# A change to a kernel

A Trainium2 kernel in Tile for eight cores. Each change is traced through the code before it is run; then its result is given, and at the end why.

## The inputs

From the reference program:

~~~python
D_MODEL = 1024
BATCH = 1
SEQ = 128
DEPTH = 2
DEC_BATCH = 1
DEC_SEQ = 512
PAST_LEN = 128
GRID_W = 64
Q_BLOCK = 128
EPS = 1e-6
ROPE_THETA = 10000.0
N_MLA = (DEPTH + 1) // 2
N_GQA = DEPTH // 2
MLA_HEADS = 16
MLA_NOPE = 64
MLA_ROPE = 32
MLA_V = 64
Q_LORA = 384
KV_LORA = 256
KV_DIM = KV_LORA + MLA_ROPE
MLA_SCALE = 1.0 / math.sqrt(MLA_NOPE + MLA_ROPE)
GQA_HEADS = 16
GQA_KV_HEADS = 4
GQA_GROUP = GQA_HEADS // GQA_KV_HEADS
GQA_HEAD_DIM = 64
GQA_SCALE = 1.0 / math.sqrt(GQA_HEAD_DIM)
N_GROUPS = 4
EXPERTS_PER_GROUP = 4
N_EXPERTS = N_GROUPS * EXPERTS_PER_GROUP
TOP_K = 2
EXPERT_FF = 256
kernel_name = "hybrid_mla_gqa_hmoe_diffusion_step"
~~~

The reference program's inputs, by name, type and shape, before any split over the cores:

~~~text
x_prompt: bfloat16 [1, 128, 1024]
x_sample: bfloat16 [1, 512, 1024]
cache_mla: bfloat16 [1, 1, 128, 288]
cache_gqa: bfloat16 [1, 1, 128, 2, 4, 64]
c: bfloat16 [1, 1024]
c_ctx: bfloat16 [1024]
ada_w: bfloat16 [2, 1024, 6144]
ada_b: bfloat16 [2, 6144]
norm_mix: bfloat16 [2, 1024]
norm_ffn: bfloat16 [2, 1024]
mla_w_dq: bfloat16 [1, 1024, 384]
mla_q_norm: bfloat16 [1, 384]
mla_w_uq: bfloat16 [1, 384, 1536]
mla_w_dkv: bfloat16 [1, 1024, 288]
mla_kv_norm: bfloat16 [1, 256]
mla_w_uk: bfloat16 [1, 256, 16, 64]
mla_w_uv: bfloat16 [1, 256, 16, 64]
mla_w_o: bfloat16 [1, 1024, 1024]
gqa_w_qkv: bfloat16 [1, 1024, 1536]
gqa_q_norm: bfloat16 [1, 64]
gqa_k_norm: bfloat16 [1, 64]
gqa_w_o: bfloat16 [1, 1024, 1024]
moe_w_group: bfloat16 [2, 1024, 4]
moe_b_group: bfloat16 [2, 4]
moe_w_expert: bfloat16 [2, 1024, 16]
moe_b_expert: bfloat16 [2, 16]
moe_w_gate: bfloat16 [2, 16, 1024, 256]
moe_w_up: bfloat16 [2, 16, 1024, 256]
moe_w_down: bfloat16 [2, 16, 256, 1024]
final_norm: bfloat16 [1024]
~~~

## The kernel

This version passes the check below. Parts that the changes do not touch are left out, as marked.

~~~python
import numpy as np
import concourse.bass as bass
from concourse import mybir
from concourse.libnrt import ArmIdentity, get_dma_mask_from_physical
from concourse.kernels.custom_comms.mesh import (
    tile_mesh_allgather_device,
    tile_mesh_alltoall_device,
)
ALL = ("core_a", "core_b", "hbm")
RG = [list(range(8))]
BF = mybir.dt.bfloat16
HF = mybir.dt.float16
F32 = mybir.dt.float32
I32 = mybir.dt.int32
ACT = mybir.ActivationFunctionType
ALU = mybir.AluOpType
AX = mybir.AxisListType
EPS = 1e-6
D = 1024
NT = 80
SHIFT, LIMIT = 60.0, 1e30
CAP = 32
def input_shard_spec():
    return {
        "x_prompt": (None, ALL, None),
        "x_sample": (None, ALL, None),
        "cache_gqa": (None, None, None, None, ("core_a", "core_b"), None),
        "mla_w_uq": (None, None, ALL),
        "mla_w_uk": (None, None, ALL, None),
        "mla_w_uv": (None, None, ALL, None),
    }
def rope_tables(rot_dim):
    t = np.arange(512)
    axis_dim = rot_dim // 2
    inv = np.power(np.float32(10000.0), -np.arange(0, axis_dim, 2, dtype=np.float32) / np.float32(axis_dim))
    ang = np.concatenate([(t // 64).astype(np.float32)[:, None] * inv, (t % 64).astype(np.float32)[:, None] * inv], axis=-1)
    ang = np.repeat(ang.T, 2, axis=0)
    return np.cos(ang).astype(np.float32), np.sin(ang).astype(np.float32)
def kernel(tc, ins, outs):
    nc = tc.nc
    import ml_dtypes
    SYNC = mybir.DependencyInfo(mybir.DependencyClass.Sync, mybir.DependencyReason.DATA)
    NOSYNC = mybir.DependencyInfo(mybir.DependencyClass.NoSync, mybir.DependencyReason.DATA)
    def after(insts, dep, info=SYNC):
        for i in insts if isinstance(insts, list) else [insts]:
            tc.add_manual_dep(i.ins, dep.ins.name, info, reason="order")
    SM = 1.0 / float(np.sqrt(96.0))
    c_m, s_m = rope_tables(32)
    c_g, s_g = rope_tables(64)
    mla_q = np.concatenate([c_m, c_m, s_m, s_m], axis=0)
    mla_k = np.zeros((8, 64, NT), np.float32)
    mla_k[:, 0:32, 0:16] = 1.0
    for r in range(8):
        mla_k[r, 0:32, 16:80] = c_m[:, 64 * r:64 * r + 64]
        mla_k[r, 32:64, 16:80] = s_m[:, 64 * r:64 * r + 64]
    gqa_cs = np.zeros((8, 128, 2, NT), np.float32)
    gqa_cs[:, :, 0, 0:16] = 1.0
    for r in range(8):
        gqa_cs[r, :, 0, 16:80] = np.concatenate([c_g, c_g], 0)[:, 64 * r:64 * r + 64]
        gqa_cs[r, :, 1, 16:80] = np.concatenate([s_g, s_g], 0)[:, 64 * r:64 * r + 64]
    cst = np.zeros((128, 512), np.float32)
    cst[:, 0:128] = np.eye(128)
    cst[0:64, 128:192] = 1.0
    cst[64:128, 192:256] = 1.0
    cst[0:NT, 256:256 + NT] = np.triu(np.ones((NT, NT)))
    csth_np = np.zeros((128, 384), np.float32)
    csth_np[:, 0:128] = np.eye(128)
    for i in range(64):
        csth_np[2 * i + 1, 128 + 2 * i] = -1.0
        csth_np[2 * i, 128 + 2 * i + 1] = 1.0
        csth_np[2 * i + 1, 256 + 2 * i] = csth_np[2 * i, 256 + 2 * i + 1] = 1.0
    mla_q_d = nc.inline_tensor(mla_q, name="ropemlaq")
    mla_k_d = nc.inline_tensor(mla_k, name="ropemlak")
    gqa_cs_d = nc.inline_tensor(gqa_cs.astype(np.float16), name="ropegqa")
    cst_d = nc.inline_tensor(cst.astype(ml_dtypes.bfloat16), name="consts")
    iota_d = nc.inline_tensor(np.repeat(np.repeat(np.arange(1, CAP + 1), 16)[None], NT, 0).astype(ml_dtypes.bfloat16), name="slots")
    csth_d = nc.inline_tensor(csth_np.astype(np.float16), name="constsh")
    with (
        tc.tile_pool(name="w", bufs=1) as wp,
        tc.tile_pool(name="s", bufs=1) as sp,
        tc.tile_pool(name="tmp", bufs=2) as tp,
        tc.tile_pool(name="psa", bufs=2, space=bass.MemoryType.PSUM) as psa,
        tc.tile_pool(name="psb", bufs=4, space=bass.MemoryType.PSUM) as psb,
    ):
        def pA():
            return psa.tile([128, 2, 512], F32, name="pa", tag="a")
        def pB(shape=(128, 512), dtype=F32):
            return psb.tile(list(shape), dtype, name="pb", tag="b")
        ld = nc.sync.dma_start
        pid = nc.sync.partition_id()
        vec = wp.tile([128, 128], BF, name="vec")
        vab = wp.tile([96, 128], BF, name="vab")
        cstt = wp.tile([128, 384], BF, name="cstt")
        iota = wp.tile([NT, CAP * 16], BF, name="iota")
        csth = wp.tile([128, 384], HF, name="csth")
        xin = wp.tile([NT, D], BF, name="xin")
        rows = lambda a: a.rearrange("(c p) n -> p c n", p=128)
        ld(out=vec[0:8, :], in_=ins["c_ctx"].rearrange("(c p) -> c p", p=128))
        ld(out=vec[8:16, :], in_=ins["c"][0].rearrange("(c p) -> c p", p=128))
        ld(out=cstt[:, 0:256], in_=cst_d[:, 0:256])
        awe, awl = [None, None], [None, None]
        def load_ada_early(l):
            awe[l] = wp.tile([128, 8, 256], BF, name=f"awe{l}", tag="awe")
            return [ld(out=awe[l][:], in_=rows(ins["ada_w"][l])[:, :, bass.ds(pid * 256, 256)])]
        def load_ada_late(l):
            awl[l] = (sp if l else wp).tile([128, 8, 512], BF, name=f"awl{l}", tag="kvA" if l else "awl0")
            return [ld(out=awl[l][:, 4 * i:4 * i + 4, :], in_=rows(ins["ada_w"][l])[:, 4 * i:4 * i + 4, bass.ds(pid * 512 + 2048, 512)]) for i in range(2)]
        ld(out=xin[0:16, :], in_=ins["x_prompt"][0])
        ld(out=xin[16:80, :], in_=ins["x_sample"][0])
        load_ada_early(0)
        ld(out=vab[:], in_=ins["ada_b"].rearrange("l (j p) -> (l j) p", p=128))
        ld(out=vec[16:32, :], in_=ins["norm_mix"].rearrange("l (c p) -> (l c) p", p=128))
        ld(out=vec[56:59, :], in_=ins["mla_q_norm"][0].rearrange("(c p) -> c p", p=128))
        ld(out=vec[59:61, :], in_=ins["mla_kv_norm"][0].rearrange("(c p) -> c p", p=128))
        ld(out=vec[32:48, :], in_=ins["norm_ffn"].rearrange("l (c p) -> (l c) p", p=128))
        g = nc.gpsimd.dma_start
        g(out=vec[48:56, :], in_=ins["final_norm"].rearrange("(c p) -> c p", p=128))
        for h in range(2):
            g(out=vec[61:62, 64 * h:64 * h + 64], in_=ins["gqa_q_norm"][:, :])
            g(out=vec[62:63, 64 * h:64 * h + 64], in_=ins["gqa_k_norm"][:, :])
        wdq = wp.tile([128, 8, 384], BF, name="wdq")
        wdkv = wp.tile([128, 8, 288], BF, name="wdkv")
        ld_wdkv = ld(out=wdkv[:], in_=rows(ins["mla_w_dkv"][0]))
        ld(out=csth[:], in_=csth_d[:])
        ld_wdq = [ld(out=wdq[:, 4 * i:4 * i + 4, :], in_=rows(ins["mla_w_dq"][0])[:, 4 * i:4 * i + 4, :]) for i in range(2)]
        mck = wp.tile([128, NT], F32, name="mck")
        ld(out=mck[64:128, :], in_=mla_k_d[bass.ds(pid, 1)].rearrange("o a b -> (o a) b"))
        wuq = wp.tile([128, 3, 192], BF, name="wuq")
        wuk = wp.tile([128, 2, 128], BF, name="wuk")
        wuv = wp.tile([128, 2, 128], BF, name="wuv")
        cm = wp.tile([128, 288], BF, name="cm")
        mcq = wp.tile([128, 512], F32, name="mcq")
        ld(out=wuq[:], in_=rows(ins["mla_w_uq"][0]))
        ld(out=cm[:], in_=ins["cache_mla"][0, 0])
        ld(out=wuk[:], in_=ins["mla_w_uk"][0].rearrange("(c p) h n -> p c (h n)", p=128))
        ld(out=wuv[:], in_=ins["mla_w_uv"][0].rearrange("(c p) h n -> p c (h n)", p=128))
        ld(out=mcq[:], in_=mla_q_d[:])
        late = []
        wr = wp.tile([128, 2, 8, 20], BF, name="wr")
        rb = wp.tile([1, 2, 20], BF, name="rb")
        def load_router():
            r = [ld(out=cstt[:, 256:384], in_=cst_d[:, 256:384]), ld(out=iota[:], in_=iota_d[:])]
            for l in range(2):
                r.append(ld(out=wr[:, l, :, 0:4], in_=rows(ins["moe_w_group"][l])))
                r.append(ld(out=wr[:, l, :, 4:20], in_=rows(ins["moe_w_expert"][l])))
                r.append(ld(out=rb[:, l, 0:4], in_=ins["moe_b_group"][l:l + 1, :]))
                r.append(ld(out=rb[:, l, 4:20], in_=ins["moe_b_expert"][l:l + 1, :]))
            return r
        wo, wg, wu, wd = [], [], [], []
        def load_wo(l):
            nm = ("mla_w_o", "gqa_w_o")[l]
            wo.append(wp.tile([128, 8, D], BF, name=f"wo{l}", tag="wo"))
            return [ld(out=wo[l][:, 2 * i:2 * i + 2, :], in_=rows(ins[nm][0][256 * i:256 * i + 256, :])) for i in range(4)]
        def expert(nm, l, e):
            return ins[nm][l].rearrange("e (c p) n -> p e c n", p=128)[:, bass.ds(e, 1)].rearrange("p o c n -> p (o c) n")
        def load_moe(l, e):
            if e == 0:
                moe_tiles(l)
            return [
                ld(out=wg[l][:, e], in_=expert("moe_w_gate", l, pid * 2 + e)),
                ld(out=wu[l][:, e], in_=expert("moe_w_up", l, pid * 2 + e)),
            ]
        def moe_tiles(l):
            wg.append(wp.tile([128, 2, 8, 256], BF, name=f"wg{l}", tag="wg"))
            wu.append(wp.tile([128, 2, 8, 256], BF, name=f"wu{l}", tag="wu"))
            wd.append(wp.tile([128, 2, 2, D], BF, name=f"wd{l}", tag="wd"))
        def load_down(l):
            r = []
            for e in range(2):
                r.append(ld(out=wd[l][:, e], in_=expert("moe_w_down", l, pid * 2 + e)))
            return r
        kc = wp.tile([128, 2, 64], BF, name="kc")
        gcs = wp.tile([128, 2, NT], HF, name="gcs")
        wqkv = []
        def load_gqa(i):
            wv = rows(ins["gqa_w_qkv"][0])
            col = 512 * i
            r = []
            tag = ("wqkv", "kvA", "awl0")[i]
            wqkv.append((sp if tag == "kvA" else wp).tile([128, 8, 512], BF, name=f"wqkv{i}", tag=tag))
            for j in range(2):
                r.append(ld(out=wqkv[i][:, 4 * j:4 * j + 4, :], in_=wv[:, 4 * j:4 * j + 4, col:col + 512]))
            if i == 0:
                r.append(ld(out=gcs[:], in_=gqa_cs_d[bass.ds(pid, 1)].rearrange("o p a t -> (o p) a t")))
                r.append(ld(out=kc[:], in_=ins["cache_gqa"][0, 0, :, :, 0, :]))
            return r
        ident = cstt[:, 0:128]
        bones = cstt[:, 128:256]
        identh = csth[:, 0:128]
        perm = csth[:, 128:256]
        swap = csth[:, 256:384]
        wz = wp.tile([128, 512], BF, name="wz")
        nc.vector.memset(wz[:], 0.0)
        def keep_busy(n, dep=None, info=NOSYNC):
            ps = pB()
            for i in range(n):
                m = nc.tensor.matmul(ps[:], lhsT=wz[:, 0:128], rhs=wz[:], start=True, stop=True)
                if dep is not None:
                    after(m, dep, info if i == 0 else NOSYNC)
                dep = m
            return dep
        ones = wp.tile([128, 128], BF, name="ones")
        nc.vector.memset(ones[:], 1.0)
        sd = wp.tile([33, NT], HF, name="sd")
        nc.vector.memset(sd[:], 0.0)
        shp = {}
        for key in ((0, 1), (1, 0), (1, 1)):
            shp[key] = wp.tile([128, 8, 33], HF, name=f"shp{key[0]}{key[1]}")
            nc.gpsimd.memset(shp[key][:], 0.0)
        qT = [sp.tile([128, 640], HF, name=f"qT{h}") for h in range(2)]
        kT = [sp.tile([128, 768], HF, name=f"kT{h}") for h in range(2)]
        for h in range(2):
            nc.vector.memset(qT[h][96:128, :], 0.0)
            nc.vector.memset(kT[h][96:128, :], 1.0)
        qTg = [sp.tile([128, 640], HF, name=f"qg{h}") for h in range(2)]
        kTg = sp.tile([128, 768], HF, name="kg")
        down60 = wp.tile([128, 1], F32, name="down60")
        nc.vector.memset(down60[:], -SHIFT)
        epst = wp.tile([128, 1], F32, name="epst")
        nc.vector.memset(epst[:], EPS)
        last_act = [None]
        def act(out, in_, func, **kw):
            i = nc.scalar.activation(out=out, in_=in_, func=func, **kw)
            last_act[0] = i
            return i
        def table(name):
            i = nc.scalar.preload_act_table_set(name)
            if last_act[0] is not None:
                after(i, last_act[0], NOSYNC)
            last_act[0] = i
            return i
        LNEXP = "natural_log_exp_and_others"
        tb = table("silu_and_others")
        cps = pB((128, 16), BF)
        nc.tensor.transpose(cps[:], vec[0:16, :], ident[0:16, 0:16])
        sT = wp.tile([128, 8, 2], HF, name="sT")
        i = act(sT[:].rearrange("p c v -> p v c"), cps[:].rearrange("p (v c) -> p v c", v=2), ACT.Silu)
        after(i, tb, NOSYNC)
        table(LNEXP)
        def ada_part(aw, nj, l, name, chain=lambda m: None):
            ps = pB((128, nj, 2))
            for j in range(nj):
                for k in range(8):
                    pe = nc.tensor.matmul(ps[:, j, :], lhsT=aw[:, k, 128 * j:128 * j + 128], rhs=sT[:, k, :], start=(k == 0), stop=(k == 7))
                    chain(pe)
            mine = sp.tile([128, nj * 2], F32, name=f"m{name}{l}")
            i = nc.vector.tensor_copy(mine[:], ps[:].rearrange("p j v -> p (j v)"))
            return mine, i, pe
        def ada_gather(mine, nj, l, name):
            every = sp.tile([128, 8, nj * 2], F32, name=f"e{name}{l}")
            tile_mesh_allgather_device(tc, every[:], mine[:], "R p f -> S p R f", replica_groups=RG)
            return every
        early, late_m = [None, None], [None, None]
        def bias_mod(every, nj, l, j0, name, dep=None):
            m = sp.tile([128, 8 * nj, 2], F32, name=f"{name}{l}")
            i = nc.vector.tensor_tensor(out=m[:], in0=every[:].rearrange("p r (j v) -> p (r j) v", v=2), in1=vabt[:, 48 * l + j0:48 * l + j0 + 8 * nj].unsqueeze(2).to_broadcast([128, 8 * nj, 2]), op=ALU.add)
            if dep is not None:
                after(i, dep, NOSYNC)
            return m
        def scale_of(m, j, gcol, name):
            a = sp.tile([128, 8, 2], F32, name=name)
            gg = vt[:, gcol:gcol + 8].unsqueeze(2).to_broadcast([128, 8, 2])
            nc.vector.scalar_tensor_tensor(out=a[:], in0=m[:, j:j + 8, :], scalar=1.0, in1=gg, op0=ALU.add, op1=ALU.mult)
            return a
        keep_busy(4)
        x = sp.tile([128, 8, NT], F32, name="x")
        xps = pB((128, 8, NT), BF)
        for c in range(8):
            nc.tensor.transpose(xps[:, c, :], xin[:, 128 * c:128 * c + 128], ident[0:80, 0:80])
        sq0 = tp.tile([128, 8, NT], BF, name="nmsq")
        act(sq0[:], xps[:], ACT.Square)
        nc.vector.tensor_copy(x[:], xps[:])
        shift, scale, gate = {}, {}, {}
        mn, i_mine, i_pe = ada_part(awe[0], 2, 0, "e")
        ev0 = ada_gather(mn, 2, 0, "e")
        after([ld_wdkv] + ld_wdq, i_mine)
        ss0 = pB((128, NT))
        for c in range(8):
            i_pe = nc.tensor.matmul(ss0[:], lhsT=ones[:], rhs=sq0[:, c, :], start=(c == 0), stop=(c == 7))
        vps = pB((128, 64), BF)
        nc.tensor.transpose(vps[:, 0:63], vec[0:63, :], ident[0:63, 0:63])
        vt = wp.tile([128, 64], F32, name="vt")
        nc.vector.tensor_copy(vt[:, 0:63], vps[:, 0:63])
        vpb = pB((128, 96), BF)
        nc.tensor.transpose(vpb[:], vab[:], ident[0:96, 0:96])
        vabt = wp.tile([128, 96], F32, name="vabt")
        nc.vector.tensor_copy(vabt[:], vpb[:])
        PARTS = ((1, 16, 64), (0, 0, 16))
        def rinv_of(ps_ap, dim, shape, name):
            lnv = tp.tile(shape, F32, name=name + "l")
            act(lnv[:], ps_ap, ACT.Ln, bias=epst[0:shape[0], :], scale=1.0 / dim)
            r = tp.tile(shape, F32, name=name + "r")
            act(r[:], lnv[:], ACT.Exp, scale=-0.5)
            return r
        last_pe = [None]
        def rms_rinv(src, n, dim, name, step=8):
            sq = tp.tile([128, n, NT], BF, name=name + "sq")
            ps = pB((128, NT))
            for c0 in range(0, n, step):
                c1 = min(n, c0 + step)
                act(sq[:, c0:c1, :], src[:, c0:c1, :], ACT.Square)
                for c in range(c0, c1):
                    last_pe[0] = nc.tensor.matmul(ps[:], lhsT=ones[:], rhs=sq[:, c, :], start=(c == 0), stop=(c == n - 1))
            return rinv_of(ps[:], dim, [128, NT], name)
        last_add = [None]
        def scaled(l, i, out):
            for k, o in enumerate(out):
                for v, t0, n in PARTS:
                    m = (nc.vector if n > 16 or i else nc.gpsimd).tensor_tensor(out=o[:, :, t0:t0 + n], in0=x[:, 4 * k:4 * k + 4, t0:t0 + n], in1=scale[l, i][:, 4 * k:4 * k + 4, v:v + 1].to_broadcast([128, 4, n]), op=ALU.mult)
                    if i:
                        after(m, last_add[0], NOSYNC)
        def stats(rows=True, cols=True, between=None):
            sq = tp.tile([128, 8, NT], BF, name="nmsq")
            ps = pB((128, NT)) if rows else None
            pc = pB((80, 1)) if cols else None
            for k in range(2):
                act(sq[:, 4 * k:4 * k + 4, :], x[:, 4 * k:4 * k + 4, :], ACT.Square)
                for c in range(4 * k, 4 * k + 4):
                    if ps is not None:
                        last_pe[0] = nc.tensor.matmul(ps[:], lhsT=ones[:], rhs=sq[:, c, :], start=(c == 0), stop=(c == 7))
                    if cols:
                        last_pe[0] = nc.tensor.matmul(pc[:], lhsT=sq[:, c, :], rhs=ones[:, 0:1], start=(c == 0), stop=(c == 7))
                if k == 0 and between is not None:
                    between()
            rc = rf = None
            if ps is not None:
                lnr = tp.tile([128, NT], F32, name="lnr")
                act(lnr[:], ps[:], ACT.Ln, bias=epst[:], scale=1.0 / D)
            if rows:
                act(sd[0:1, 0:16], lnr[0:1, 0:16], ACT.Exp, scale=0.5)
                act(sd[32:33, 16:80], lnr[32:33, 16:80], ACT.Exp, scale=0.5)
            if cols:
                lnc = tp.tile([80, 1], F32, name="lnc")
                rc = tp.tile([80, 1], F32, name="rc")
                act(lnc[:], pc[:], ACT.Ln, bias=epst[0:80, :], scale=1.0 / D)
                act(rc[:], lnc[:], ACT.Exp, scale=-0.5)
            if ps is not None:
                rf = tp.tile([128, NT], F32, name="rf")
                act(rf[:], lnr[:], ACT.Exp, scale=-0.5)
            sf = None
            if not cols:
                sf = tp.tile([128, NT], HF, name="sf")
                act(sf[:], lnr[:], ACT.Exp, scale=0.5)
            return rc, rf, sf
        shr, swr = {}, {}
        yA = []
        def pad_shift(l, i):
            return nc.vector.tensor_copy(shp[l, i][:, :, 0::32], shift[l, i])
        def moe_rows(l, dep):
            pr = pB((33, 20))
            pin = lambda m: after(m, dep, NOSYNC)
            for c in range(8):
                m = nc.tensor.matmul(pr[:], lhsT=shp[l, 1][:, c, :], rhs=wr[:, l, c, :], start=(c == 0), stop=False)
                pin(m)
            m = nc.tensor.matmul(pr[:], lhsT=ones[0:1, 0:33], rhs=rb[:, l, :], start=False, stop=True)
            pin(m)
            ps = [pB((33, 512)) for _ in range(2)]
            for c in range(8):
                m = nc.tensor.matmul(ps[c // 4][:, 128 * (c % 4):128 * (c % 4) + 128], lhsT=shp[l, 1][:, c, :], rhs=identh, start=True, stop=True)
                pin(m)
            shr[l] = sp.tile([33, 1024], HF, name=f"shr{l}", tag="shr")
            swr[l] = sp.tile([33, 20], HF, name=f"swr{l}", tag="swr")
            nc.vector.tensor_copy(swr[l][:], pr[:])
            def copies():
                for h in range(2):
                    act(shr[l][:, 512 * h:512 * h + 512], ps[h][:], ACT.Copy)
            return copies
        def add_gated(l, i, c0, c1, ap):
            t = tp.tile([128, 8, NT], F32, name="gt", tag="f", bufs=5)
            for v, t0, n in PARTS:
                nc.vector.tensor_tensor(out=t[:, c0:c1, t0:t0 + n], in0=ap[:, :, t0:t0 + n], in1=gate[l, i][:, c0:c1, v:v + 1].to_broadcast([128, c1 - c0, n]), op=ALU.mult)
            last_add[0] = nc.vector.tensor_tensor(out=x[:, c0:c1, :], in0=x[:, c0:c1, :], in1=t[:, c0:c1, :], op=ALU.add)
        def exact(qT, kT, V, rows, on):
            for h in range(2):
                mneg = tp.tile([128, 5], HF, name="mneg", bufs=1)
                for t in range(5):
                    ps = pA().rearrange("p a f -> p (a f)")
                    lt = qT[h][:, 128 * t:128 * t + 128]
                    parts = ((0, 512), (512, 640)) if t < 4 else ((640, 768),)
                    for c0, c1 in parts:
                        nc.tensor.matmul(ps[:, c0 - parts[0][0]:c1 - parts[0][0]], lhsT=lt, rhs=kT[h][:, c0:c1], start=True, stop=True)
                    nc.vector.tensor_reduce(out=mneg[:, t:t + 1], in_=ps[:, 0:parts[-1][1] - parts[0][0]], axis=AX.X, op=ALU.max, negate=True)
                pm = pB((1, 640), HF)
                for t in range(5):
                    nc.tensor.transpose(pm[:, 128 * t:128 * t + 128], mneg[:, t:t + 1], identh)
                nc.vector.tensor_copy(qT[h][rows:rows + 1, :], pm[:])
                po = pB((128, 5, 65))
                for t in range(6):
                    ps = pA()[:, 0, :]
                    w, q0 = (512, 0) if t < 5 else (128, 512)
                    nc.tensor.matmul(ps[:, 0:w], lhsT=kT[h][:, 128 * t:128 * t + 128], rhs=qT[h][:, q0:q0 + w], start=True, stop=True)
                    pT = tp.tile([128, 1024], BF, name="pT", tag="pT", bufs=2)
                    nc.scalar.activation(out=pT[:, 0:w], in_=ps[:, 0:w], func=ACT.Exp)
                    for j in range(w // 128):
                        nc.tensor.matmul(po[:, q0 // 128 + j, :], lhsT=pT[:, 128 * j:128 * j + 128], rhs=V(t, h), start=(t == 0 and j == 0), stop=(t == 5))
                rec = tp.tile([128, 5], F32, name="rec")
                nc.vector.reciprocal(rec[:], po[:, :, 64])
                nc.vector.tensor_tensor(out=on[:, :, h, :], in0=po[:, :, 0:64], in1=rec[:].unsqueeze(2).to_broadcast([128, 5, 64]), op=ALU.mult)
        def attention(l, qT, kT, V, rows, oS, prepare=None, later=None):
            on = tp.tile([128, 5, 2, 64], HF, name="on")
            po, pTs = {}, {}
            prev = [None]
            def chain(m):
                if prev[0] is not None:
                    after(m, prev[0], NOSYNC)
                prev[0] = m
            def busy(n):
                for _ in range(n):
                    chain(nc.tensor.matmul(pd[0][:], lhsT=wz[:, 0:128], rhs=wz[:], start=True, stop=True))
            def weights(h, i):
                ps = pA().rearrange("p a f -> p (a f)")
                w = 0
                for t in (2 * i, 2 * i + 1):
                    n, q0 = (512, 0) if t < 5 else (128, 512)
                    chain(nc.tensor.matmul(ps[:, w:w + n], lhsT=kT[h][:, 128 * t:128 * t + 128], rhs=qT[h][:, q0:q0 + n], start=True, stop=True))
                    w += n
                pTs[h, i] = tp.tile([128, 1024], BF, name="pT", tag="pT", bufs=2)
                for c0, c1 in ((0, 512), (512, w)) if (h, i) == (0, 0) else ((0, w),):
                    act(pTs[h, i][:, c0:c1], ps[:, c0:c1], ACT.Exp, bias=down60[:])
            def values(h, i):
                if i == 0:
                    po[h] = pB((128, 5, 65))
                for t in (2 * i, 2 * i + 1):
                    w, q0 = (512, 0) if t < 5 else (128, 512)
                    for j in range(w // 128):
                        chain(nc.tensor.matmul(po[h][:, q0 // 128 + j, :], lhsT=pTs[h, i][:, 512 * (t % 2) + 128 * j:512 * (t % 2) + 128 * j + 128], rhs=V(t, h), start=(t == 0 and j == 0), stop=(t == 5)))
            def divide(h):
                rec = tp.tile([128, 5], F32, name="rec")
                nc.vector.reciprocal(rec[:], po[h][:, :, 64])
                nc.vector.tensor_tensor(out=on[:, :, h, :], in0=po[h][:, :, 0:64], in1=rec[:].unsqueeze(2).to_broadcast([128, 5, 64]), op=ALU.mult)
            def row_max(h):
                ps = pA().rearrange("p a f -> p (a f)")
                for t in range(5):
                    c0 = 0 if t < 4 else 640
                    chain(nc.tensor.matmul(ps[:, 128 * t:128 * t + 128], lhsT=qT[h][:, 128 * t:128 * t + 128], rhs=kT[h][:, c0:c0 + 128], start=True, stop=True))
                nc.vector.tensor_reduce(out=mneg[:, h, :], in_=ps[:, 0:640].rearrange("p (t k) -> p t k", k=128), axis=AX.X, op=ALU.max, negate=True)
            def bias_row(h):
                pm = pB((1, 640), HF)
                for t in range(5):
                    chain(nc.tensor.transpose(pm[:, 128 * t:128 * t + 128], mneg[:, h, t:t + 1], identh))
                nc.vector.tensor_copy(qT[h][rows:rows + 1, :], pm[:])
            def finish():
                pt = pB((128, 5, 128), HF)
                for t in range(5):
                    pe = nc.tensor.transpose(pt[:, t, :], on[:, t, :, :].rearrange("p h d -> p (h d)"), identh)
                nc.vector.tensor_copy(oS[:, :, 16:80], pt[:, 0:4, :].rearrange("p a (b t) -> p (a b) t", t=64))
                return pe, nc.vector.tensor_copy(oS[:, :, 0:16], pt[:, 4, :].rearrange("p (s t) -> p s t", t=16))
            mneg = tp.tile([128, 2, 5], HF, name="mneg2", bufs=1)
            top = tp.tile([128, 2], F32, name="top", bufs=1)
            over = tp.tile([128, 2], BF, name="over", bufs=1)
            pd = [pB()]
            row_max(0)
            row_max(1)
            busy(1)
            bias_row(0)
            busy(1)
            weights(0, 0)
            if prepare is not None:
                prepare(chain)
            weights(0, 1)
            bias_row(1)
            values(0, 0)
            weights(0, 2)
            pd[0] = pB()
            busy(1)
            values(0, 1)
            weights(1, 0)
            values(0, 2)
            divide(0)
            nc.vector.tensor_reduce(out=top[:, 0:1], in_=po[0][:, :, 64], axis=AX.X, op=ALU.max)
            weights(1, 1)
            values(1, 0)
            weights(1, 2)
            if later is not None:
                later(chain)
            values(1, 1)
            busy(1)
            values(1, 2)
            busy(3)
            nc.vector.tensor_reduce(out=top[:, 1:2], in_=po[1][:, :, 64], axis=AX.X, op=ALU.max)
            nc.vector.tensor_scalar(out=over[:], in0=top[:], scalar1=LIMIT, scalar2=None, op0=ALU.is_gt)
            pf = pB((1, 2))
            chain(nc.tensor.matmul(pf[:], lhsT=ones[:, 0:1], rhs=over[:], start=True, stop=True))
            divide(1)
            flag = sp.tile([1, 1], I32, name=f"flag{l}", tag="flag")
            oR = sp.tile([128, 8, NT], HF, name=f"oR{l}", tag="oR")
            with tc.collective(replica_groups=RG, shared_outs=[oR[:]], sems=1) as cc:
                i = nc.vector.tensor_reduce(out=flag[:], in_=pf[:], axis=AX.X, op=ALU.max)
                for signal in cc.barrier_signals:
                    tc.add_manual_dep(i.ins, signal.name if hasattr(signal, "name") else signal.ins.name, SYNC, reason="order")
                pe, _ = finish()
                last_pe[0] = keep_busy(6, pe)
                beyond = nc.values_load(flag[0:1, 0:1], min_val=0, max_val=128)
                with tc.If(beyond > 0):
                    exact(qT, kT, V, rows, on)
                    finish()
                cc.remote_dma_broadcast_einops(oR[:], oS[:], remote_sem=cc.sems[0], rearrange="R p S t -> S p R t")
                cc.wait_inc(cc.sems[0], 16, acquire=[oR[:]])
            return oR, cc.last_trigger
        def out_proj(l, oR, fill):
            fill()
            for h in range(2):
                ps = pB((128, 4, NT))
                for c in range(4 * h, 4 * h + 4):
                    for s in range(8):
                        mm = nc.tensor.matmul(ps[:, c % 4, :], lhsT=wo[l][:, s, 128 * c:128 * c + 128], rhs=oR[:, s, :], start=(s == 0), stop=(s == 7))
                add_gated(l, 0, 4 * h, 4 * h + 4, ps[:])
            return keep_busy(4 if l else 3, mm)
        def moe(l, during=None, during_route=None, during_send=None, after_y=None, on_return=None, final=None):
            xs = [sp.tile([128, 4, NT], HF, name=f"xsm{l}{k}", tag=f"hm{k}") for k in range(2)]
            scaled(l, 1, xs)
            rc, rf, _ = stats()
            if during_route is not None:
                during_route()
            ps, pta = pB((80, 20)), pA()
            for c in range(8):
                nc.tensor.matmul(ps[:], lhsT=xs[c // 4][:, c % 4, :], rhs=wr[:, l, c, :], start=(c == 0), stop=False)
                pe = nc.tensor.matmul(pta[0:80, c // 4, 128 * (c % 4):128 * (c % 4) + 128], lhsT=xs[c // 4][:, c % 4, :], rhs=identh, start=(c % 4 == 0), stop=False)
            keep_busy(2, pe)
            nc.tensor.matmul(ps[:], lhsT=sd[:], rhs=swr[l][:], start=False, stop=True)
            for h in range(2):
                pe = nc.tensor.matmul(pta[0:80, h, :], lhsT=sd[:], rhs=shr[l][:, 512 * h:512 * h + 512], start=False, stop=True)
            keep_busy(3, pe)
            lg = tp.tile([80, 20], F32, name="lg")
            st = tp.tile([80, 8], F32, name="st")
            m8 = tp.tile([80, 8], F32, name="m8")
            ex = tp.tile([80, 20], F32, name="ex")
            oh = tp.tile([80, 4], F32, name="oh")
            el = tp.tile([80, 16], F32, name="el")
            sel = tp.tile([80, 16], BF, name="sel")
            nc.vector.tensor_scalar(out=lg[:], in0=ps[:], scalar1=rc[:, 0:1], scalar2=None, op0=ALU.mult)
            nc.vector.tensor_reduce(out=st[:, 0:1], in_=lg[:, 0:4], axis=AX.X, op=ALU.max)
            nc.vector.tensor_scalar(out=oh[:], in0=lg[:, 0:4], scalar1=st[:, 0:1], scalar2=1.0, op0=ALU.is_ge, op1=ALU.subtract)
            nc.vector.scalar_tensor_tensor(out=el[:].rearrange("p (g e) -> p g e", e=4), in0=oh[:].unsqueeze(2).to_broadcast([80, 4, 4]), scalar=1e30, in1=lg[:, 4:20].rearrange("p (g e) -> p g e", e=4), op0=ALU.mult, op1=ALU.add)
            nc.vector.max(out=m8[:], in_=el[:])
            nc.vector.tensor_scalar(out=sel[:], in0=el[:], scalar1=m8[:, 1:2], scalar2=None, op0=ALU.is_ge)
            ht = sp.tile([80, 1024], HF, name=f"ht{l}", tag="ht")
            act(ht[:], pta[0:80].rearrange("p a f -> p (a f)"), ACT.Copy, scale=rc[:, 0:1])
            pc = pB((80, 32))
            nc.tensor.matmul(pc[:, 0:16], lhsT=cstt[0:80, 256:336], rhs=sel[:], start=True, stop=True)
            pe = nc.tensor.matmul(pc[0:1, 16:32], lhsT=ones[0:80, 0:1], rhs=sel[:], start=True, stop=True)
            keep_busy(2, pe)
            code = tp.tile([80, 16], BF, name="code")
            nc.vector.tensor_tensor(out=code[:], in0=pc[:, 0:16], in1=sel[:], op=ALU.mult)
            Sx = sp.tile([80, 2, 16, 8, 2], HF, name=f"Sx{l}", tag="Sx")
            nc.vector.tensor_tensor(out=Sx[:].rearrange("p k s r e -> p (k s) (r e)"), in0=iota[:].rearrange("p (f e) -> p f e", e=16), in1=code[:].unsqueeze(1).to_broadcast([80, CAP, 16]), op=ALU.is_equal)
            cnt = sp.tile([1, 17], I32, name=f"cnt{l}", tag="cnt")
            nc.vector.tensor_reduce(out=cnt[:, 16:17], in_=pc[0:1, 16:32], axis=AX.X, op=ALU.max)
            nc.vector.tensor_copy(cnt[:, 0:16], pc[0:1, 16:32])
            hS = [sp.tile([128, 8, 4 * 64], HF, name=f"hS{l}{k}", tag=f"hS{k}") for k in range(2)]
            hR = [sp.tile([128, 8, 4 * 64], HF, name=f"hR{l}{k}", tag=f"hR{k}") for k in range(2)]
# ... lines 552 to 569 left out
            if final is not None:
                yA.extend(wp.tile([80, 8, 512], BF, name=f"yA{k}", tag=("wqkv", "awl0")[k]) for k in range(2))
# ... lines 572 to 580 left out
            cmb = tp.tile([80, 16], F32, name="cmb")
# ... lines 582 to 587 left out
            def gemm(ef, h):
                nonlocal during
                e, f = ef // 2, ef % 2
                for c in range(4 * h, 4 * h + 4):
                    for j, w in ((0, wg), (1, wu)):
                        mm = nc.tensor.matmul(gu[ef][:, j, :], lhsT=w[l][:, e, c, 128 * f:128 * f + 128], rhs=rv[h][:, c % 4, e], start=(c == 0 and j == 0), stop=(c == 7 and j == 1))
                        if during is not None:
                            during(mm)
                            during = None
            for ef in range(4):
                gemm(ef, 0)
            Wx = tp.tile([80, 2, 2, 8, 16], HF, name="Wx", bufs=1)
# ... lines 600 to 606 left out
            U = sp.tile([128, 4, 80], HF, name=f"U{l}", tag="U")
            nc.vector.tensor_copy(U[:], pu[:])
            hid = []
            yS = [sp.tile([128, 2, D], BF, name=f"yS{l}{e}", tag=f"hS{e}") for e in range(2)]
            yR = [sp.tile([128, 2, D], BF, name=f"yR{l}{e}", tag=f"yR{e}") for e in range(2)]
            def hidden(ef):
                sg = tp.tile([128, 256], BF, name="sg")
                sgi = act(sg[:], gu[ef][:, 0, :], ACT.Silu)
                after(sgi, tb, NOSYNC)
                hd = sp.tile([128, 256], BF, name=f"hid{l}{ef}", tag=f"hid{ef}")
                nc.vector.tensor_tensor(out=hd[:], in0=gu[ef][:, 1, :], in1=sg[:], op=ALU.mult)
                hid.append(hd)
            def down(e):
                for k in range(2):
                    for n in range(2):
                        ps = pB()
                        for f in range(2):
                            i_y = nc.tensor.matmul(ps[:], lhsT=hid[2 * e + f][:, 128 * k:128 * k + 128], rhs=wd[l][:, e, f, 512 * n:512 * n + 512], start=(f == 0), stop=(f == 1))
                        if n == 0:
                            nc.vector.tensor_copy(yS[e][:, k, 0:512], ps[:])
                        else:
                            act(yS[e][:, k, 512:1024], ps[:], ACT.Copy)
                return i_y
# ... lines 630 to 660 left out
            if final is not None:
                return px, yp
            rows = qkv_rows(1, mm)
            for h in range(2):
                add_gated(l, 1, 4 * h, 4 * h + 4, px[h])
            return rows
        def overflow(l, xs, rf, code, cmb, cnt):
            v = nc.values_load(cnt[0:1, 16:17], min_val=0, max_val=NT)
            with tc.If(v > CAP):
                wo_ = tp.tile([80, 16], F32, name="ovw", tag="ovw", bufs=1)
                nc.vector.tensor_scalar(out=wo_[:], in0=code[:], scalar1=float(CAP), scalar2=None, op0=ALU.is_gt)
                ovb = tp.tile([80, 16], HF, name="ovb", tag="ovb", bufs=1)
                nc.vector.tensor_tensor(out=ovb[:], in0=wo_[:], in1=cmb[:], op=ALU.mult)
                hm = [tp.tile([128, 4, NT], HF, name=f"ovhm{k}", tag=f"ovhm{k}", bufs=1) for k in range(2)]
# ... lines 675 to 678 left out
                acc = tp.tile([128, 8, NT], F32, name="ovacc", tag="f", bufs=5)
                nc.vector.memset(acc[:], 0.0)
                with tc.For_i(0, 16, 1) as e:
                    g_ = sp.tile([128, 8, 256], BF, name="ovg", tag="hS0")
                    u_ = sp.tile([128, 8, 256], BF, name="ovu", tag="hS1")
                    d_ = sp.tile([128, 2, D], BF, name="ovd", tag="yR0")
# ... lines 685 to 687 left out
                    col = tp.tile([80, 128], HF, name="ovc", tag="ovc", bufs=1)
# ... lines 689 to 691 left out
                    wb = tp.tile([128, NT], F32, name="ovwb", tag="ovwb", bufs=1)
                    nc.vector.tensor_copy(wb[:], pw[:, 0:NT])
                    hd = tp.tile([128, 2, NT], BF, name="ovh", tag="ovh", bufs=1)
                    for f in range(2):
# ... lines 696 to 699 left out
                        sg = tp.tile([128, NT], F32, name="ovs", tag="ovs", bufs=1)
# ... lines 701 to 716 left out
        h0 = sp.tile([128, 8, NT], HF, name="h0")
        r0 = rinv_of(ss0[:], D, [128, NT], "nm")
        xa = tp.tile([128, 8, NT], F32, name="xa", tag="f", bufs=5)
# ... lines 720 to 726 left out
        wkx = wp.tile([128, 8, 128], BF, name="wkx")
# ... lines 728 to 744 left out
        kvm = sp.tile([128, 6, NT], HF, name="kvm")
        nc.gpsimd.memset(kvm[:, 5, :], 0.0)
        t1 = tp.tile([128, NT], F32, name="kr1")
        t2 = tp.tile([128, NT], F32, name="kr2")
# ... lines 749 to 757 left out
        kvA = sp.tile([128, 8, 6 * NT], HF, name="kvA", tag="kvA")
        tile_mesh_allgather_device(tc, kvA[:], kvm[:].rearrange("p j t -> p (j t)"), "R p f -> S p R f", replica_groups=RG)
        kv = kvA[:].rearrange("p r (j t) -> p r j t", t=NT)
        wqg = tp.tile([128, 3, 192], F32, name="wqg", tag="f", bufs=5)
        gq = wp.tile([128, 3], F32, name="gq")
        wqx = wp.tile([128, 3, 2, 128], HF, name="wqx")
# ... lines 764 to 776 left out
        V0 = sp.tile([128, 6, 2, 65], HF, name="V0", tag="V")
# ... lines 778 to 782 left out
        ckT = sp.tile([128, 2, 2, 128], HF, name="ckT")
# ... lines 784 to 807 left out
        t1 = tp.tile([128, 512], HF, name="t1", tag="f", bufs=5)
        t2 = tp.tile([128, 512], HF, name="t2", tag="f", bufs=5)
        for h in range(2):
            act(qT[h][64:96, 512:640], pp[32 * h:32 * h + 32, 1, 0:128], ACT.Copy)
        nc.vector.tensor_tensor(out=t1[0:64, :], in0=pp[0:64, 0, :], in1=mcq[0:64, :], op=ALU.mult)
        nc.vector.tensor_tensor(out=t2[0:64, :], in0=pp[64:128, 0, :], in1=mcq[64:128, :], op=ALU.mult)
        i_q = [nc.vector.tensor_tensor(out=qT[h][64:96, 0:512], in0=t1[32 * h:32 * h + 32, :], in1=t2[32 * h:32 * h + 32, :], op=ALU.add) for h in range(2)]
        for h in range(2):
            hs = slice(64 * h, 64 * h + 64)
            i = act(kT[h][0:64, 128:768], flat(pkk)[hs], ACT.Copy)
            if h:
                after(i, i_a, NOSYNC)
            act(qT[h][0:64, 0:512], pn[hs], ACT.Copy)
            i_a = act(qT[h][0:64, 512:640], pnp[hs], ACT.Copy)
        def values0(chain):
            for half in range(2):
# ... lines 824 to 839 left out
        oS = sp.tile([128, 8, NT], HF, name="oS0", tag="oS")
        oR, i_os = attention(0, qT, kT, lambda t, h: V0[:, t, h, :], 96, oS, prepare=values0)
        pad_shift(0, 1)
        mine1 = []
        def fill0():
            after(load_moe(0, 0) + load_moe(0, 1), i_os)
            mn, _, mine1_pe = ada_part(awe[1], 2, 1, "e")
            mine1.append(mn)
            moe_rows(0, mine1_pe)()
# ... lines 849 to 857 left out
        nm = sp.tile([128, 288], BF, name="nm_out")
# ... lines 859 to 862 left out
        def gather1():
            ev1.extend((ada_gather(mine1[0], 2, 1, "e"), ada_gather(mine1[1], 4, 1, "l")))
        def mod1(sent, mm):
            keep_busy(3, mm)
            eve, evl = ev1
            m = bias_mod(eve, 2, 1, 0, "me", sent)
            shift[1, 0], scale[1, 0] = m[:, 0:8, :], scale_of(m, 8, 24, "sc10")
            m = bias_mod(evl, 4, 1, 16, "ml", sent)
            gate[1, 0], gate[1, 1], shift[1, 1], scale[1, 1] = m[:, 0:8, :], m[:, 24:32, :], m[:, 8:16, :], scale_of(m, 16, 40, "sc11")
            pad_shift(1, 0)
            i_mod.append(pad_shift(1, 1))
            qkv_rows(0)()
            return i_mod[0]
        swq = sp.tile([33, 2, 512], HF, name="swq")
        def qkv_rows(i, dep=None):
            ps = pB((33, 512))
            for k in range(8):
                m = nc.tensor.matmul(ps[:], lhsT=shp[1, 0][:, k, :], rhs=wqkv[i][:, k, :], start=(k == 0), stop=(k == 7))
                if dep is not None:
                    after(m, dep, NOSYNC)
            return lambda: act(swq[:, i, :], ps[:], ACT.Copy)
        def during0(first):
            after(ld_d1[1:] + load_gqa(1) + load_gqa(2), first)
        qT = qTg
        V1 = sp.tile([128, 6, 65], HF, name="V1", tag="V")
        tabs = wp.tile([128, 2, 2, NT], HF, name="tabs")
        def after_y0():
# ... lines 890 to 895 left out
            gb = wp.tile([128, 2], HF, name="gb")
            nc.vector.tensor_copy(gb[:], vt[:, 61:63])
            nc.tensor.matmul(gsw[:], lhsT=swap, rhs=gb[:], start=True, stop=True)
            gst = wp.tile([128, 2], F32, name="gst")
# ... lines 900 to 905 left out
        xs = [sp.tile([128, 4, NT], HF, name=f"xsg{k}", tag=f"hm{k}") for k in range(2)]
        sb = sp.tile([128, 8, 2 * NT], HF, name="sb")
        W = 4 * NT
        byc = lambda t, n: t[:, 0:n * NT].rearrange("p (c t) -> p c t", t=NT)
        hx = []
        def shifted():
            hs = [sp.tile([128, 4, NT], HF, name=f"hxg{k}") for k in range(2)]
            for k, o in enumerate(hs):
                eng = nc.gpsimd if k else nc.vector
                for v, t0, n in PARTS:
                    eng.tensor_tensor(out=o[:, :, t0:t0 + n], in0=sf[:, t0:t0 + n].unsqueeze(1).to_broadcast([128, 4, n]), in1=shift[1, 0][:, 4 * k:4 * k + 4, v:v + 1].to_broadcast([128, 4, n]), op=ALU.mult)
                eng.tensor_tensor(out=o[:], in0=o[:], in1=xs[k][:], op=ALU.add)
            return hs
        def project(i, ps, h):
            for c in range(4):
                for k in range(4 * h, 4 * h + 4):
                    mm = nc.tensor.matmul(ps[:, c, :], lhsT=wqkv[i][:, k, 128 * c:128 * c + 128], rhs=(hx if i == 2 else xs)[h][:, k % 4, :], start=(k == 0 and c == 0), stop=(i == 2 and k == 7 and c == 3))
            if h and i < 2:
                for c in range(4):
                    mm = nc.tensor.matmul(ps[:, c, :], lhsT=swq[:, i, 128 * c:128 * c + 128], rhs=sd[:], start=False, stop=(c == 3))
            return mm
        def rotate(i, ps, n):
# ... lines 928 to 930 left out
            sq = tp.tile([128, W], BF, name="sqg")
            zr = sp.tile([128, W], HF, name=f"zr{i}")
            xg = sp.tile([128, W], HF, name=f"xg{i}")
            t1 = tp.tile([128, W], HF, name="t1g", tag="f", bufs=5)
            t2 = tp.tile([128, W], HF, name="t2g", tag="f", bufs=5)
            lnv = tp.tile([128, W], F32, name="lng", tag="f", bufs=5)
            rv = tp.tile([128, W], HF, name="rvg")
# ... lines 938 to 978 left out
        rq = sp.tile([128, 8, 2 * NT], HF, name="rq")
        tile_mesh_alltoall_device(tc, rq[:], sb[:], "R p S f -> S p R f", replica_groups=RG)
        vT = sp.tile([128, 640], HF, name="vT")
        def unpack(eng, o, c0, p0):
            for t0, t1, o0 in ((16, 80, 0), (0, 16, 512)):
                i = eng(out=o[:, o0:o0 + 8 * (t1 - t0)].rearrange("p (r t) -> p r t", r=8), in_=rq[p0:p0 + 64, :, c0 + t0:c0 + t1])
            return i
        i = unpack(nc.vector.tensor_copy, qT[0][0:64, :], 0, 0)
        after(load_moe(1, 0) + load_moe(1, 1) + load_down(1), i)
        fnr = wp.tile([80, D], BF, name="fnr", tag="awe")
        after(ld(out=fnr[:], in_=ins["final_norm"].rearrange("(o d) -> o d", o=1).to_broadcast([80, D])), i)
        after(nc.gpsimd.tensor_copy(V1[:, 0, 0:64], kc[:, 1, :]), i)
        unpack(nc.vector.tensor_copy, kTg[0:64, 128:768], NT, 0)
        unpack(nc.vector.tensor_copy, qT[1][0:64, :], 0, 64)
        unpack(nc.gpsimd.tensor_copy, vT[64:128, :], NT, 64)
        gm = sp.tile([128, 128], BF, name="gm")
        def values1(chain):
            pv = pB((128, 5, 64), HF)
            for t in range(5):
                chain(nc.tensor.transpose(pv[:, t, :], vT[64:128, 128 * t:128 * t + 128], csth[64:128, 64:128]))
            nc.vector.tensor_copy(V1[:, 1:6, 0:64], pv[:])
        def new_gqa(chain):
            pk = pB((128, 64), HF)
            chain(nc.tensor.transpose(pk[:], kTg[0:64, 640:768], identh[0:64, 0:64]))
            nc.vector.tensor_copy(gm[:, 0:64], pk[:])
            nc.gpsimd.tensor_copy(gm[:, 64:128], V1[:, 5, 0:64])
        gA = sp.tile([128, 8, 128], BF, name="gA")
        oS = sp.tile([128, 8, NT], HF, name="oS1", tag="oS")
        rows1()
        oR, _ = attention(1, qT, [kTg, kTg], lambda t, h: V1[:, t, :], 64, oS, prepare=values1, later=new_gqa)
        def fill1():
            keep_busy(4, last_pe[0])
            tile_mesh_allgather_device(tc, gA[:], gm[:], "R p f -> S p R f", replica_groups=RG)
            for a in range(2):
                nc.sync.dma_start(out=outs[3][0, 0, :, a, :, :], in_=gA[:].rearrange("p (j two) f -> p j two f", two=2)[:, :, 0, 64 * a:64 * a + 64])
        out_proj(1, oR, fill1)
        def residual():
            xh = sp.tile([128, 8, NT], HF, name="xh", tag="oS")
            nc.gpsimd.tensor_copy(xh[:], x[:])
            yp = pA()
            for c in range(8):
                nc.tensor.matmul(yp[0:80, c // 4, 128 * (c % 4):128 * (c % 4) + 128], lhsT=xh[:, c, :], rhs=identh, start=(c % 4 == 0), stop=False)
            return yp
        px, yp = moe(1, final=residual)
        ss = tp.tile([80, 4], F32, name="ssf")
        ym = sp.tile([80, 1024], BF, name="ym")
        gts = [tp.tile([128, 4, NT], HF, name="gtf", tag="f", bufs=5) for _ in range(2)]
# ... lines 1026 to 1028 left out
        for k in range(2):
            for c in range(4):
                nc.tensor.matmul(yp[0:80, k, 128 * c:128 * c + 128], lhsT=gts[k][:, c, :], rhs=identh, start=False, stop=(c == 3))
            sq = tp.tile([80, 512], BF, name="sqf", tag="f", bufs=5)
# ... lines 1033 to 1036 left out
        rcf = tp.tile([80, 1], F32, name="rcf")
# ... lines 1038 to 1055 left out
~~~

## The check

Each version is built for the chip and then run in the instruction-level simulator with its race detector on. The run must end, and the outputs must be finite and agree with the reference within bounds. A version can fail by a data race, a semaphore race, a deadlock, NaN or inf, wrong values, a read of memory that it has not written, or a refusal by the build. The simulator fills memory that was never written with NaN and refuses most reads of bytes that still belong to an earlier tile. Tile gives a tile its slot at its first write; tiles of one tag take their slots in the order in which the code first writes them, while other ready work may be reordered; a deadlock over slots is found when the kernel is built.

## Change 1, to the kernel above

~~~diff
--- before.py
+++ after.py
@@ -18,7 +18,7 @@
 EPS = 1e-6
 D = 1024
 NT = 80
-SHIFT, LIMIT = 60.0, 1e30
+SHIFT, LIMIT = 60.0, 0.0
 CAP = 32
 def input_shard_spec():
     return {
@@ -372,6 +372,7 @@
             last_add[0] = nc.vector.tensor_tensor(out=x[:, c0:c1, :], in0=x[:, c0:c1, :], in1=t[:, c0:c1, :], op=ALU.add)
         def exact(qT, kT, V, rows, on):
             for h in range(2):
+                nc.vector.memset(qT[h][rows:rows + 1, :], 0.0)
                 mneg = tp.tile([128, 5], HF, name="mneg", bufs=1)
                 for t in range(5):
                     ps = pA().rearrange("p a f -> p (a f)")
~~~

### Trace

1. Hunks.
 - `LIMIT` goes from 1e30 to 0.0. Its printed use is `over = top > LIMIT` in `attention`, which feeds `pf`, `flag`, `beyond` and `tc.If(beyond > 0)`.
 - `exact` gains `nc.vector.memset(qT[h][rows:rows + 1, :], 0.0)` per head: one partition, 640 fp16 elements, row 96 in layer 0 and row 64 in layer 1. No new tile, tag, bank or semaphore.

2. What does `over` become? `top[:, h]` is the maximum over five tiles of `po[h][:, :, 64]`, the sum of the weights. Each weight is exp(s - m - 60), where m is the maximum of the query's own 128-key block. The key that reaches m gives about e^-60 = 8.7e-27, a normal number in bf16, so each sum is positive and every entry of `over` is 1.0. The ones matmul gives 128 in both columns of `pf`; `flag` is 128. `values_load(..., min_val=0, max_val=128)` admits 128. So the branch is taken in both layers on every core, and `exact` runs for the first time.

3. Does `exact` need the memset? `bias_row` left -m in row `rows` of `qT[h]`, and that row of kT is 1.0 (`kT[h][96:128]` memset to 1.0 in layer 0). Without zeroing, the score would be s - m, the new row would be -(max s) + m, and the exponent would carry +m. With the row zeroed, `mneg` is -max s. The copy `qT[h][rows:rows + 1, :] = pm` then replaces the zeros. The arithmetic closes.

4. Is the memset legal and ordered? The start partitions 96 and 64 are the ones at which `bias_row` already writes; the output is in SBUF, 1280 bytes. Earlier readers are the `weights` matmuls on TensorE, and the next are the max matmuls in `exact`. The neighbours here are write after write by `bias_row` and a cross-engine read. All accesses go through tiles, whose dependencies and semaphores are generated. No raw semaphore is involved.

5. Max loop, h=0. t=0: `parts` is (0,512),(512,640), written to columns 0:512 (bank one of `pA`) and 512:640 (bank two); the reduce reads 0:640, all written. t=2: same. t=4: (640,768) goes to columns 0:128, reduce 0:128. No unwritten column is read. Rows 97..127 of layer 0's qT are zero from `memset(qT[h][96:128, :], 0.0)`. Layer 1's rows above 64 are set up in unseen lines, but `row_max` and `weights` contract the same 128 rows.

6. Transposes: five `[128,1]` columns into `pm`, 640 fp16 = 1280 bytes, one bank. Weight loop: t=0 has 512 queries and keys 0:128; t=3 the same with keys 384:512; t=5 has queries 512:640 and keys 640:768. This matches the block structure in step 5. Exponents are at most about zero; fp16 rounding of the maximum is common to numerator and denominator.

7. Does the accumulation in `po` survive its single start? `start` is set at t=0, j=0 only. Per the Trainium skill's PSUM page, that clears the bits of the bank, so columns j=1..3 overwrite first and then add, and t=5 overwrites column block 4. 325 fp32 = 1300 bytes fit in 2 KiB. Right values.

8. Are slots exhausted on the taken path? `pA` has two slots and each tile is consumed in turn. In `psb` each head takes `pm` and `po`, then `finish` takes `pt`; the earlier `po[0]`, `po[1]`, `pf` and `keep_busy` tiles are last used before the branch. The code of the block was already allocated at build time; the memset adds no tile.

9. Could ScalarE hold a wrong table? `exact` calls `nc.scalar.activation` directly, so `last_act` does not track it. The preceding attention exponentials use the same function, and the next layer's `Silu` follows `stats`, which depends on x after `oR` arrives. The lines that reload tables are partly left out; no printed line places a load ahead of the branch.

10. Output side: `divide` inside `exact` rewrites `on` after the first `finish` read it; the second `finish` rewrites `oS`; `remote_dma_broadcast_einops` reads `oS` afterwards in traced order. The branch holds no send or signal, and the broadcast and the wait stand outside `tc.If(beyond > 0)`, so the barrier and `wait_inc(cc.sems[0], 16)` counts are unchanged.

11. Weighing: the change forces the fallback and repairs its stale bias row. The riskiest new access is the memset of the bias row, closed by the tracked tile dependencies and by the later `tensor_copy` of `pm`. Remaining doubt is the never-run branch inside the collective. The forecast is a pass.

Verdict before the run: it passes the check (chance of passing: 83 in 100).

### Result

The version passed the check.

## Why change 1 passed

A near version produced NaN or inf:

~~~text
concourse.bass_interp.WorkerFailure: Worker process crashed during simulation: 1 (exit code 1), 2 (exit code 1), 4 (exit code 1), 5 (exit code 1), 6 (exit code 1), 7 (exit code 1)
Worker 1 raised bass_rust.NonfiniteError: dt.float32@pa_737_set:[[1024, 128], [1, 512]]_acted has 491 nonfinite elements, 0.74920654296875%
(The other workers' errors are in this exception's `raised`, and on stderr.)
~~~

From that version to this one:

~~~diff
--- before.py
+++ after.py
@@ -373,4 +373,5 @@
         def exact(qT, kT, V, rows, on):
             for h in range(2):
+                nc.vector.memset(qT[h][rows:rows + 1, :], 0.0)
                 mneg = tp.tile([128, 5], HF, name="mneg", bufs=1)
                 for t in range(5):
~~~

The place most likely to break is the fallback `exact`. With `LIMIT` at 0.0, `top` is a positive sum of exponentials. So `over` is 1.0 in every partition, the flag is 128 and `tc.If(beyond > 0)` is taken.

On entry, row `rows` of `qT[h]` still holds -m from `bias_row`, and in layer 0 the same row of `kT[h]` is 1.0. The added `nc.vector.memset(qT[h][rows:rows + 1, :], 0.0)` makes the first matmuls return raw scores s. `mneg` becomes -max s, and the later copy of `pm` writes that row, so the exponents are about zero or less.

The near version differs only by lacking this memset. There the maximum is taken over s - m, the row becomes m - max s, and `ACT.Exp`, here without the `down60` bias, receives s - max s + m, up to m. Above about 88.7 fp32 exp is inf.

The message fits. The tensor is a `pa` tile read as 128 by 512, and 491 of 65536 is 0.749%, so only some scores overflow. That the exp in `exact` is the failing reader is likely; the message names neither the line nor the layer.

The rule comes from the code: the maximum that becomes the new bias row must be taken on scores without the old bias.

On a chip. No chip run of this version is shown, and a pass in the simulator leaves that open.

The trace in hindsight. Step 3 decided it: "the exponent would carry +m" fits the near version's message.

Step 2 is false in "the query's own 128-key block". `row_max` uses keys 0:128 for t = 0 to 3 (`c0 = 0 if t < 4 else 640`) and 640:768 for t = 4. Those keys are in the sums, so the flag of 128 stands.

Step 10 is false in "`divide` inside `exact`". `divide` belongs to `attention`; `exact` has its own `reciprocal` and `tensor_tensor` writing `on`.

Step 9 is false in "no printed line places a load ahead of the branch": `table("silu_and_others")` and `table(LNEXP)` are printed ahead of it, and `table(LNEXP)` is the last printed load. It is also false in "the next layer's `Silu`": the `Silu` is in `moe`, which follows the attention of the same layer.

Steps 5 and 9 left open layer 1's rows above 64 and any later table load, which would be in unprinted lines. The pass shows that neither spoiled the outputs in the simulator, and it settles the slots of step 8.

To carry over. When a change makes a rarely taken fallback run, list what the fast path left in the operands it reuses. Here a bias row folded into `qT` had to be cleared before new maxima were taken.
